# A change to a kernel

A Trainium2 kernel in raw Bass. Each change is traced through the code before it is run; then its result is given, and at the end why.

## The inputs

From the reference program:

~~~python
D_MODEL = 1024
BATCH = 1
SEQ = 512
DEPTH = 2
NORM_EPS = 1e-6
PLE_DIM = 256
D_FF = 2816
FFN_HALF = 0.5
BRANCH_WIDTH = D_MODEL // 2
N_BRANCHES = 3
MASK_VALUE = -1e30
ATTN_HEAD_DIM = 64
ATTN_HEADS = BRANCH_WIDTH // ATTN_HEAD_DIM
ATTN_KV_HEADS = ATTN_HEADS // 4
ATTN_GROUP = ATTN_HEADS // ATTN_KV_HEADS
WINDOW = 128
ATTN_BLOCK = 128
ATTN_SCALE = ATTN_HEAD_DIM ** -0.5
ATTN_IN = (ATTN_HEADS + 2 * ATTN_KV_HEADS) * ATTN_HEAD_DIM
RWKV_HEAD_DIM = 64
RWKV_HEADS = BRANCH_WIDTH // RWKV_HEAD_DIM
RWKV_W_RANK = 64
RWKV_A_RANK = 64
RWKV_G_RANK = 128
RWKV_GN_EPS = 64e-5
RWKV_DECAY_SCALE = math.exp(-0.5)
RWKV_WIDTHS = (BRANCH_WIDTH, BRANCH_WIDTH, BRANCH_WIDTH, RWKV_W_RANK, RWKV_A_RANK, RWKV_G_RANK)
RWKV_OFFSETS = tuple(int(o) for o in np.cumsum(RWKV_WIDTHS)[:-1])
RWKV_IN = sum(RWKV_WIDTHS)
HGRN_KEY_DIM = 128
HGRN_HEADS = BRANCH_WIDTH // HGRN_KEY_DIM
HGRN_VAL_DIM = BRANCH_WIDTH // HGRN_HEADS
HGRN_CHUNK = 64
HGRN_IN = 4 * BRANCH_WIDTH
~~~

The reference program's inputs, by name, type and shape:

~~~text
x: float32 [1, 512, 1024]
p: float32 [2, 1, 512, 256]
ffn1_norm: float32 [2, 1024]
ffn1_w_gate: float32 [2, 1024, 2816]
ffn1_w_up: float32 [2, 1024, 2816]
ffn1_w_down: float32 [2, 2816, 1024]
mix_norm: float32 [2, 1024]
w_in: float32 [2, 1024, 7680]
attn_sinks: float32 [2, 8]
rwkv_mu: float32 [2, 1792]
rwkv_w0: float32 [2, 512]
rwkv_w_up: float32 [2, 64, 512]
rwkv_a0: float32 [2, 512]
rwkv_a_up: float32 [2, 64, 512]
rwkv_g_up: float32 [2, 128, 512]
rwkv_k_k: float32 [2, 512]
rwkv_k_a: float32 [2, 512]
rwkv_r_k: float32 [2, 8, 64]
rwkv_ln_w: float32 [2, 512]
rwkv_ln_b: float32 [2, 512]
hgrn_lb: float32 [2, 512]
hgrn_norm: float32 [2, 128]
w_branch: float32 [2, 3, 512, 1024]
w_o: float32 [2, 1024, 1024]
ffn2_norm: float32 [2, 1024]
ffn2_w_gate: float32 [2, 1024, 2816]
ffn2_w_up: float32 [2, 1024, 2816]
ffn2_w_down: float32 [2, 2816, 1024]
ple_norm: float32 [2, 1024]
ple_w_gate: float32 [2, 1024, 1024]
ple_w_proj: float32 [2, 256, 1024]
final_norm: float32 [1024]
~~~

## The kernel

This version passes the check below. Parts that the changes do not touch are left out, as marked.

~~~python
from contextlib import ExitStack
import numpy as np
import concourse.bass as bass
from concourse import mybir
F32 = mybir.dt.float32
F32R = mybir.dt.float32r
I32 = mybir.dt.int32
ALU = mybir.AluOpType
ACT = mybir.ActivationFunctionType
AX = mybir.AxisListType
P = 128
SEQ = 512
# ... lines 13 to 16 left out
KD = D // P
# ... lines 18 to 20 left out
HD = 64
C = SEQ // HD
PAIRS = 4
# ... lines 24 to 30 left out
Z_Q, Z_K, Z_V = 0, 4, 5
Z_R, Z_RK, Z_RV, Z_WA, Z_G = 6, 10, 14, 18, 19
Z_HQ, Z_HF, Z_HI, Z_HO = 20, 24, 28, 32
Z_GATE, Z_TILES = 36, 60
Y_A, Y_B, Y_C = 0, 4, 8
W_BUF = KD * P
class Signal:
    def __init__(self, sem, ahead=1):
        self.sem, self.ahead = sem, ahead
    def at(self, n):
        return n + self.ahead
class Turns:
# ... lines 43 to 47 left out
    def nth(self, layer, section, lap, k=1):
        return layer * self.total + lap * self.per[section] + (self.base[section] + k)
SECTIONS = [("f1a_up", HALF_TILES[0], 1, (1, 1)), ("f1a_down", 4, 2, (1, 1)), ("f1b_up", HALF_TILES[1], 1, (1, 1)), ("f1b_down", 4, 2, (1, 1)),
            ("in_ab", 10, 1, (1, 1)), ("in_c", 4, 2, (1, 1, 1, 1)), ("in_gates", 4, 3, (2, 2, 1, 1)),
            ("merge", 4, 3, (1, 1, 1, 1, 1, 1)), ("w_o", 4, 1, (1, 1)),
# ... lines 53 to 77 left out
           "bonus_g"]
RW_DVE = (["dk", "k", "dr", "r", "dv", "v", "cs", "ka", "kp", "rk", "kmax", "krs", "kk", "b", "kq", "bh", "bonus", "kh",
           "NT_0", "NT_1", "X_0", "X_1", "A2T_0", "A2T_1"]
          + [f"{w}{l}_{h}" for l in _LV[:-1] for w in ("T", "XT", "X") for h in (0, 1)]
          + [f"{w}{LEVELS - 2}_{h}" for w in ("T", "XT") for h in (0, 1)]
          + ["B1T_0", "B1T_1", "B2T_0", "B2T_1", "R2", "M00", "M01", "M10", "MT"] + [f"Z{c}" for c in range(1, C)]
# ... lines 84 to 90 stand in the diff
HG_DVE = (["fl", "f", "bsum"] + [f"{x}_{j}" for j in (0, 1) for x in ("m0", "m1", "mx", "max")]
          + [f"{x}_{j}" for j in (0, 1) for x in ("den", "rec", "probs")] + ["d0", "d1"]
          + [x for l in range(LEVELS) for x in (f"d{l + 2}" if l + 2 < LEVELS else ("qb", "dend")[l + 2 - LEVELS], f"att{l}")]
          + ["S1", f"att{LEVELS}", "S2", "S3", "orec", "on", "y"])
LY_DVE = ["zero", "mt_zero", "dwa", "wa", "dg", "g", "att_zero"]
LY_ACT = ["tanh", "sigmoid", "lora_wa", "lora_g", "k00", "k01", "k10", "k11", "v"]
LY_PE = ["v"]
MASK_STEPS = 53
def step(table, n, name):
    return n * len(table) + (table.index(name) + 1)
def pe_mark(ins, signal, table, name, order):
    order.append(name)
    return ins.then_inc(signal.sem, 1)
def build_trunk(nc, d, out):
    ctx = ExitStack()
    with ctx:
        def sb(name, shape, dt=F32, scope=ctx):
            return scope.enter_context(nc.sbuf_tensor(name, shape, dt))
        def signal(name, ahead=1):
            return Signal(ctx.enter_context(nc.semaphore(name)), ahead)
# ... lines 111 to 131 left out
        before = sb("before", [P, P])
# ... lines 133 to 138 left out
        eye64 = sb("eye64", [P, HD])
        sinks = sb("sinks", [P, DEPTH * 8])
        lb = sb("lb", [P, DEPTH * PAIRS])
# ... lines 142 to 187 left out
        y_ = cs
# ... lines 189 to 195 left out
        zq = sb("zq", [P, SEQ], F32, hg)
        qs = sb("qs", [P, SEQ], F32, hg)
# ... lines 198 to 201 left out
        hz = sb("hz", [P, 4, SEQ], F32, hg)
        fg = sb("fg", [P, SEQ], F32, hg)
        logf = sb("logf", [P, SEQ], F32, hg)
# ... lines 205 to 207 left out
        hog = sb("hog", [P, SEQ], F32, hg)
# ... lines 209 to 216 left out
        ho = sb("ho", [P, SEQ], F32, hg)
# ... lines 218 to 254 left out
        yd = nc.dram_tensor("y_scratch", (12, P, SEQ), F32, kind="Internal").ap()
# ... lines 256 to 295 left out
        hz_in = dma_signal("hz_in")
        zq_in = dma_signal("zq_in")
        ya_out, yb_out, yc_out = dma_signal("ya_out"), dma_signal("yb_out"), dma_signal("yc_out")
# ... lines 299 to 309 left out
        w_dve = signal("rwkv_vector", len(RW_DVE))
        h_pe = signal("hgrn_products", len(HG_PE))
        h_act = signal("hgrn_scalar", len(HG_ACT))
        h_pool = signal("hgrn_pool", len(HG_POOL))
        h_dve = signal("hgrn_vector", len(HG_DVE))
# ... lines 315 to 330 left out
        def kview(w, k0, nk):
            return w[k0 * P:(k0 + nk) * P, :].rearrange("(k p) n -> p k n", p=P)
        block = ctx.enter_context(nc.Block())
        @block.sync
        def _(sp):
            for L in range(DEPTH):
                for name, n in ROWS:
                    src = d[name][L] if name != "rwkv_r_k" else d[name][L].rearrange("h k -> (h k)")
                    sp.dma_start(rows[COL[name]:COL[name] + n, L, :],
                                 src.rearrange("(r c) -> r c", c=P)).then_inc(rows_in, 16)
                sp.dma_start(rows[LAYER_COLS:LAYER_COLS + 8, L, :],
                             d["final_norm"].rearrange("(r c) -> r c", c=P)).then_inc(rows_in, 16)
            sp.dma_start(sinks[:], d["attn_sinks"].rearrange("l h -> (l h)").partition_broadcast(P)).then_inc(sinks_in, 16)
            sp.dma_start(xin[:], d["x"][0].rearrange("(t p) c -> p t c", p=P)).then_inc(x_in, 16)
            def load(L, section, lap, k, slot, src, n):
                use = SLOT.nth(L, section, lap, k)
                dst = wraw[:, slot, 0:n].rearrange("p (k c) -> p k c", c=P)
                before = sp.snap(w_lo[slot].at(use - 1))
                sp.wait_ge(w_lo[slot].sem, before)
                sp.dma_start(dst, src).then_inc(landed[slot], 16)
            def ffn_loads(L, f):
                tile0 = 0
                for half, tiles in zip("ab", HALF_TILES):
                    with sp.Fori(0, tiles) as j:
                        cols_j = bass.ds(sp.snap(j * P + tile0 * P), P)
# ... lines 356 to 358 left out
                    with sp.Fori(0, KD // 2) as lap:
                        for i in range(2):
                            cols_m = bass.ds(sp.snap(lap * (2 * P) + i * P), P)
                            for s in (0, 1):
                                load(L, f"f{f}{half}_down", lap, i + 1, s,
                                     kview(d[f"ffn{f}_w_down"][L], tile0 + s * nk, nk)[:, :, cols_m], nk * P)
                    tile0 += tiles
            def mixer_loads(L):
                win = kview(d["w_in"][L], 0, KD)
                def in_tile(section, lap, q, tile):
                    load(L, section, lap, q // 2 + 1, q % 2, win[:, :, bass.ds(tile * P if isinstance(tile, int) else sp.snap(tile * P), P)], W_BUF)
                for q in range(2):
                    in_tile("in_ab", 0, q, Z_WA + q)
                with sp.Fori(1, 10) as lap:
                    for q in range(2):
                        in_tile("in_ab", lap, q, lap * 2 + (q - 2))
                sp.wait_ge(used[1].sem, used[1].at(SLOT.nth(L, "f1b_down", 3, 2)))
                for dst, src in ((lora_wa[0:64, :], d["rwkv_w_up"]), (lora_wa[64:P, :], d["rwkv_a_up"]), (lora_g[:], d["rwkv_g_up"])):
                    sp.dma_start(dst[:, 0:WIDTH], src[L]).then_inc(lora_in, 16)
                    sp.dma_start(dst[:, WIDTH:WIDTH + P], src[L][:, 0:P]).then_inc(lora_in, 16)
# ... lines 379 to 387 stand in the diff
                        load(L, "merge", lap, q // 2 + 1, q % 2, kview(d["w_branch"][L, q % 3], 0, PAIRS)[:, :, cols_m], PAIRS * P)
                with sp.Fori(0, KD // 2) as lap:
                    for q in range(2):
                        cols_m = bass.ds(sp.snap(lap * (2 * P) + q * P), P)
                        load(L, "w_o", lap, 1, q, kview(d["w_o"][L], 0, KD)[:, :, cols_m], W_BUF)
            with sp.Fori(0, DEPTH) as L:
                ffn_loads(L, 1)
                mixer_loads(L)
                ffn_loads(L, 2)
                sp.wait_ge(used[1].sem, used[1].at(SLOT.nth(L, "f2b_down", 3, 2)))
                sp.dma_start(praw[:], d["p"][L, 0].rearrange("(t p) c -> p t c", p=P)).then_inc(p_in, 16)
                with sp.Fori(0, KD // 2) as lap:
                    for i in range(2):
                        cols_m = bass.ds(sp.snap(lap * (2 * P) + i * P), P)
                        load(L, "ple", lap, i + 1, 0, kview(d["ple_w_gate"][L], 0, KD)[:, :, cols_m], W_BUF)
                        load(L, "ple", lap, i + 1, 1, kview(d["ple_w_proj"][L], 0, 2)[:, :, cols_m], 2 * P)
            for t in range(TT):
                sp.wait_ge(out_copied.sem, 2 * t + 2)
                sp.dma_start(out[0, t * P:(t + 1) * P, :], fout[:, t, :]).then_inc(stored, 16)
            sp.wait_ge(stored, 16 * TT)
        @block.tensor
        def _(pe):
            for s in (*used, n_sum, p_turned, w_pe, h_pe, l_pe):
                pe.sem_inc(s.sem, s.ahead)
# ... lines 412 to 427 left out
            def chunk(L, section, lap, k, slot, nk, hi, lo, k0, b, first, last, between=None, event=None,
                      span=None):
                use = SLOT.nth(L, section, lap, k)
                k_from, k_to = span or (0, nk)
                if k_from == 0:
                    pe.wait_ge(w_lo[slot].sem, w_lo[slot].at(use))
                for i in range(k_from, k_to):
# ... lines 435 to 438 left out
                    pe.matmul(bank[b][:], wh, hi[:, k0 + i, :], start=first and i == 0, stop=False)
                    pe.matmul(bank[b][:], wh, lo[:, k0 + i, :], start=False, stop=False)
                    mm = pe.matmul(bank[b][:], wl, hi[:, k0 + i, :], start=False, stop=last and i == nk - 1)
# ... lines 442 to 445 left out
            def bank_free(L, section, lap, b, k=1):
                pe.wait_ge(read[b].sem, read[b].at(BANK[b].nth(L, section, lap, k) - 1))
# ... lines 448 to 469 left out
            def in_tile(L, section, lap, q, b, k=1, between=None, event=None, span=None):
                if span is None or span[0] == 0:
                    bank_free(L, section, lap, b, k)
                chunk(L, section, lap, q // 2 + 1, q % 2, KD, ghi, glo, 0, b, True, True, between, event, span)
            def rwkv_lap(L, lap):
# ... lines 475 to 477 left out
                G = lambda q, k0, k1, between=None: in_tile(L, "in_c", lap, q, q, 1, between, None, (k0, k1))
                W = lambda sig, table, name: pe.wait_ge(sig.sem, sig.at(step(table, n, name)))
# ... lines 480 to 484 left out
                pe.wait_ge(l_act.sem, l_act.at(step(LY_ACT, L, "lora_g")))
                pe.wait_ge(w_pool.sem, w_pool.at(step(RW_POOL, n - 1, "lora_g")))
                pe.wait_ge(w_dve.sem, w_dve.at(step(RW_DVE, n - 1, "yc")))
                pe.wait_ge(w_act.sem, w_act.at(step(RW_ACT, n - 1, "y_sd")))
# ... lines 489 to 567 left out
                W(w_dve, RW_DVE, "B1T_1")
                W(w_dve, RW_DVE, "B2T_0")
                for h in range(2):
                    for t in range(TT):
                        mm = pe.matmul(bank[6][h * HD:(h + 1) * HD, t * P:(t + 1) * P], PG[:, h, t, 0:HD], NT[:, h, t, :],
                                       start=True, stop=True)
                done(mm, "R2")
                for par in range(2):
                    b = bank[7] if par == 0 else bank[4]
                    tok = slice(par * 64, par * 64 + 64)
                    for h in range(2):
                        hc = slice(h * HD, (h + 1) * HD)
                        for t in range(TT):
                            pe.matmul(b[hc, t * HD:(t + 1) * HD], PG[tok, h, t, 0:HD], b_tok[tok, t, hc], start=True, stop=True)
                            o = b[hc, (TT + t) * HD:(TT + t + 1) * HD]
                            pe.matmul(o, k_tok[tok, t, hc], v_tok[tok, t, hc], start=True, stop=False)
                            mm = pe.matmul(o, b_tok[tok, t, hc], PG[tok, h, t, HD:P], start=False, stop=True)
                    done(mm, f"state_{par}")
                W(w_dve, RW_DVE, "B2T_1")
                W(w_dve, RW_DVE, "MT")
                def state_step(i):
                    c = i + 1
                    if c <= C - 2:
                        W(w_dve, RW_DVE, f"Z{c}")
                        done(pe.matmul(bank[5][:, c * HD:(c + 1) * HD], MT[:, c, :], Z[:, c, :], start=True, stop=True), f"Z{c + 1}")
                G(3, 1, 8, state_step)
                W(w_dve, RW_DVE, f"Z{C - 1}")
                W(w_dve, RW_DVE, "R2")
                for h, b in ((0, bank[6]), (1, bank[4])):
                    hc = slice(h * HD, (h + 1) * HD)
                    for t in range(TT):
                        o = b[hc, t * P:(t + 1) * P]
                        pe.matmul(o, v_tok[:, t, hc], X[:, h, t, :], start=True, stop=False)
                        for c in (2 * t, 2 * t + 1):
                            if c:
                                pe.matmul(b[hc, c * HD:(c + 1) * HD], Z[hc, c, :], r_[hc, c * HD:(c + 1) * HD],
                                          start=False, stop=False)
                        mm = pe.matmul(o, PG[:, h, t, HD:P], NT[:, h, t, :], start=False, stop=True)
                    done(mm, f"y_{h}")
                W(w_dve, RW_DVE, "y_1")
                W(w_act, RW_ACT, "y_0")
                done(pe.matmul(bank[5][:], head_ones[:], y_[:], start=True, stop=True), "mean")
                W(w_act, RW_ACT, "y_sq")
                done(pe.matmul(bank[6][:], head_ones[:], tmp[:], start=True, stop=True), "var")
                assert order == RW_PE, order
            def hgrn_lap(L, lap):
                n = pe.snap(L * PAIRS + lap)
# ... lines 615 to 623 stand in the diff
                    jr = slice(j * 64, j * 64 + 64)
                    for t in range(TT):
                        o = bank[4 + 2 * j + t // 2]
                        for half in range(2):
                            kb = max(t - 1 + half, 0)
                            c0 = (t % 2) * 2 * P + half * P
                            mm = pe.matmul(o[:, c0:c0 + P], qs[jr, t * P:(t + 1) * P], kcur[jr, kb * P:(kb + 1) * P],
# ... lines 631 to 633 left out
                G(1)
                for j in range(2):
                    W(h_dve, HG_DVE, f"probs_{j}")
# ... lines 637 to 642 left out
                G(2)
                for j in range(2):
                    W(h_act, HG_ACT, f"probT_{j}1")
# ... lines 646 to 651 left out
                for t in range(TT):
                    mm = pe.transpose(bank[5][:, t * P:(t + 1) * P], hz[:, 2, t * P:(t + 1) * P], ident[:])
                done(mm, "hv")
                for l in range(LEVELS + 1):
                    W(h_pool, HG_POOL, f"qk{min(l, LEVELS - 1)}")
                    if l >= 2:
                        W(h_dve, HG_DVE, f"att{l - 2}")
                    b = bank[6 + l % 2]
                    for t in range(TT):
                        c = slice(t * P, (t + 1) * P)
                        if l < LEVELS:
                            mm = pe.matmul(b[:, c], qk[:, l % 2, c], qk[:, l % 2, c], start=True, stop=True)
# ... lines 664 to 671 stand in the diff
                    mm = pe.transpose(bank[4][:, t * P:(t + 1) * P], dd[:, 1, t * P:(t + 1) * P], ident[:])
                done(mm, "hk")
                W(h_act, HG_ACT, "hk_tok")
                for t in range(TT - 1):
                    mm = pe.matmul(bank[5][:, t * P:(t + 1) * P], hk_tok[:, t, :], hv_tok[:, t, :], start=True, stop=True)
                done(mm, "dS")
                G(5)
                W(h_dve, HG_DVE, "S3")
                for t in range(TT):
                    c = slice(t * P, (t + 1) * P)
# ... lines 682 to 685 left out
                W(h_act, HG_ACT, "o_sq")
                done(pe.matmul(bank[7][:], ones[:], hsq[:], start=True, stop=True), "o_norm")
                assert order == HG_PE, order
            def mixer(L):
                in_tile(L, "in_ab", 0, 0, 0, event=4 * L + 1)
                norm(4 * L + 1)
                in_tile(L, "in_ab", 0, 1, 1)
                with pe.Fori(1, 10) as lap:
                    for q in range(2):
                        in_tile(L, "in_ab", lap, q, q)
                with pe.Fori(0, PAIRS) as lap:
                    rwkv_lap(L, lap)
                pe.wait_ge(kv_in, 32 * L + 32)
                pe.wait_ge(w_dve.sem, w_dve.at(step(RW_DVE, 4 * L + 3, "y_1")))
# ... lines 700 to 702 left out
                with pe.Fori(0, PAIRS) as lap:
                    hgrn_lap(L, lap)
                with pe.Fori(0, KD // 2) as lap:
                    for q in range(6):
                        pe.wait_ge(m_lo.sem, m_lo.at(12 * L + PAIRS * (q % 3 + 1)))
                        bank_free(L, "merge", lap, q)
                        chunk(L, "merge", lap, q // 2 + 1, q % 2, PAIRS, yhi, ylo, (q % 3) * PAIRS, q, True, True)
# ... lines 710 to 749 left out
        def _(act):
            for s in (*w_hi, g_hi, g_sq, n_rms, f_sig, f_hi, p_hi, p_sig, w_act, h_act, l_act, m_hi, m_sig, m_mhi):
                act.sem_inc(s.sem, s.ahead)
            act.wait_ge(const.sem, 3)
            for i, sem in enumerate((*stage_out, ya_out, yb_out, yc_out)):
                act.dma_start(primer[i], ident[:]).then_inc(sem, 16)
            def convert(L, section, lap, k, slot, n=W_BUF):
# ... lines 757 to 759 left out
                act.activation(whi[:, slot, 0:n], wraw[:, slot, 0:n], ACT.Copy).then_inc(w_hi[slot].sem, 1)
            def prep(e, m, i, gain, hi):
                n = 8 * e + m + 1
                act.wait_ge(g_sum.sem, g_sum.at(n - 2))
                act.activation(hi[:, m, :], x[:, m, :], ACT.Copy, scale=gain).then_inc(g_hi.sem, 1)
                act.activation(xsq[:, i, :], x[:, m, :], ACT.Square).then_inc(g_sq.sem, 1)
            def norm(e):
                act.wait_ge(n_sum.sem, n_sum.at(e + 1))
                act.wait_ge(n_rstd.sem, n_rstd.at(e))
                act.activation(rstd[:], bank[7][:], ACT.Sqrt, scale=1.0 / D, bias=eps_col[:, 0:1]).then_inc(n_rms.sem, 1)
# ... lines 770 to 772 left out
            act.activation(lb[:, PAIRS:2 * PAIRS], lb_rest[:, 0:PAIRS], ACT.Sigmoid).then_inc(lb_sig.sem, 1)
# ... lines 774 to 778 left out
            def ffn(L, f, event, next_gain):
                done = L * (2 * sum(HALF_TILES)) + (f - 1) * sum(HALF_TILES)
                for half, tiles in zip("ab", HALF_TILES):
# ... lines 782 to 784 left out
                    with act.Fori(0, tiles) as j:
# ... lines 786 to 792 left out
                        act.activation(hhi[:, j, :], h[:], ACT.Copy).then_inc(f_hi.sem, 1)
# ... lines 794 to 803 left out
            def send(L, section, lap, b, tile, k=1):
                act.wait_ge(read[b].sem, read[b].at(BANK[b].nth(L, section, lap, k)))
                tile = tile if isinstance(tile, int) else act.snap(tile)
                act.dma_start(zd[bass.ds(tile, 1), :, :].rearrange("a p c -> p (a c)"), stage[:, b, :])\
                   .then_inc(stage_out[b], 16)
            def fetch(dst, tile, sem):
                tile = tile if isinstance(tile, int) else act.snap(tile)
                act.dma_start(dst, zd[bass.ds(tile, 1), :, :].rearrange("a p c -> p (a c)")).then_inc(sem, 16)
            def ahead(L, section, lap, q, n=W_BUF):
                convert(L, section, lap, (q + 1) // 2 + 1, (q + 1) % 2, n)
            def rwkv_lap(L, lap):
# ... lines 815 to 817 left out
                W = lambda sig, table, name, back=0: act.wait_ge(sig.sem, sig.at(step(table, n - back, name)))
# ... lines 819 to 825 left out
                W(w_dve, RW_DVE, "y", 1)
                done(act.activation(g_[:], bank[6][:], ACT.Copy), "g")
                done(act.activation(lw_g[:], bank[6][:], ACT.Copy, scale=col("rwkv_ln_w")), "lw_g")
                W(w_dve, RW_DVE, "yn", 1)
                W(w_dve, RW_DVE, "k")
                done(act.activation(kk[:], k_[:], ACT.Copy, scale=col("rwkv_k_k")), "kk_raw")
                done(act.activation(tmp[:], k_[:], ACT.Square, scale=col("rwkv_k_k")), "kk_sq")
                W(w_dve, RW_DVE, "v")
                for i, z0 in enumerate((Z_R, Z_RK, Z_RV)):
                    fetch(zr[:, i, 1:SEQ + 1], lap + (z0 + 1), rkv_in)
                W(w_dve, RW_DVE, "kmax")
                done(act.activation(tmp[:], tmp[:], ACT.Sqrt), "kk_root")
                W(w_dve, RW_DVE, "cs")
                done(act.activation(dec[:], cs[:], ACT.Exp, scale=-DECAY), "dec")
                done(act.activation(inc[:], cs[:], ACT.Exp, scale=DECAY), "inc")
                ahead(L, "in_c", lap, 1)
                W(w_dve, RW_DVE, "kk")
                first = lambda t: t[:].rearrange("p (c s) -> p c s", s=HD)[:, :, 0]
                done(act.activation(first(kq), first(kk), ACT.Copy), "kq0")
                W(w_pe, RW_PE, "turn_v")
                done(act.activation(v_tok[:], bank[6][:].rearrange("p (t c) -> p t c", t=TT), ACT.Copy), "v_tok")
                ahead(L, "in_c", lap, 2)
                W(w_pe, RW_PE, "turn_kq")
                done(act.activation(rhs[:, :, :, 0, :], bank[7][:].rearrange("p (t h c) -> p t h c", t=TT, h=2),
                                    ACT.Copy, scale=-1.0), "kq_tok")
                W(w_pe, RW_PE, "turn_bh")
                done(act.activation(b_tok[:], bank[4][:].rearrange("p (t c) -> p t c", t=TT), ACT.Copy), "b_tok")
                W(w_pe, RW_PE, "turn_kh")
                done(act.activation(k_tok[:], bank[5][:].rearrange("p (t c) -> p t c", t=TT), ACT.Copy), "k_tok")
                W(w_pe, RW_PE, "A2v")
                done(act.activation(rhs[:, :, :, 1, :], bank[4][:].rearrange("p (h t c) -> p t h c", t=TT, h=2),
                                    ACT.Copy), "A2v_tok")
                send(L, "in_c", lap, 0, lap * 4 + Z_HQ)
                send(L, "in_c", lap, 1, lap * 4 + (Z_HQ + 1))
                for h in range(2):
                    W(w_pe, RW_PE, f"PG_{h}")
                    done(act.activation(PG[:, h, :, :], bank[4 + h][:].rearrange("p (t c) -> p t c", t=TT), ACT.Copy), f"PG_{h}")
                ahead(L, "in_c", lap, 3)
                for par, b in ((0, bank[7]), (1, bank[4])):
                    W(w_pe, RW_PE, f"state_{par}")
                    done(act.activation(NZ[:].rearrange("p (t a) c -> p a t c", a=2)[:, par, :, :],
                                        b[:, TT * HD:2 * TT * HD].rearrange("p (t c) -> p t c", t=TT), ACT.Copy), f"NZ_{par}")
                W(w_dve, RW_DVE, "bonus")
                done(act.activation(bonus[:], bonus[:], ACT.Identity, bias=col("rwkv_ln_b")), "bonus_b")
                send(L, "in_c", lap, 2, lap * 4 + (Z_HQ + 2))
                send(L, "in_c", lap, 3, lap * 4 + (Z_HQ + 3))
                W(w_pe, RW_PE, "y_0")
                done(act.activation(y_[0:HD, :], bank[6][0:HD, :], ACT.Copy), "y_0")
                W(w_dve, RW_DVE, "yc")
# ... lines 875 to 882 stand in the diff
                order = []
                done = lambda ins, name: pe_mark(ins, h_act, HG_ACT, name, order)
# ... lines 885 to 903 stand in the diff
                act.wait_ge(sinks_in, 16)
                for j in range(2):
                    sink = sinks[:, bass.ds(act.snap(n * 2 + j), 1)]
                    W(h_dve, HG_DVE, f"max_{j}")
                    for t in range(TT):
                        ins = act.activation(sc[:, j, t, :], sc[:, j, t, :], ACT.Exp, bias=small[:, j, 1, t:t + 1],
# ... lines 910 to 912 left out
                ahead(L, "in_gates", lap, 1)
                send(L, "in_gates", lap, 0, lap * 6 + Z_GATE)
                for j in range(2):
                    for g in range(2):
                        W(h_pe, HG_PE, f"probT_{j}{g}")
                        done(act.activation(pT_[:, j, 2 * g:2 * g + 2, :, :].rearrange("p t a c -> p (t a c)"),
                                            bank[4 + 2 * j + g][:], ACT.Copy), f"probT_{j}{g}")
                send(L, "in_gates", lap, 1, lap * 6 + (Z_GATE + 1))
                ahead(L, "in_gates", lap, 2)
                act.wait_ge(ya_out, 16 * n + 16)
                W(h_pe, HG_PE, "att")
                done(act.activation(yatt[:], bank[4][:], ACT.Copy), "yatt")
                W(h_pe, HG_PE, "hv")
                done(act.activation(hv_tok[:], tokens(bank[5][:]), ACT.Copy), "hv_tok")
# ... lines 927 to 932 stand in the diff
                    m = 1 << l
                    half = lambda t: t[:, l % 2, :].rearrange("p (b a m) -> p b a m", a=2, m=m)
                    W(h_dve, HG_DVE, f"d{l}")
                    if l >= 2:
                        W(h_pool, HG_POOL, f"qk{l - 2}")
                    act.activation(half(ex)[:, :, 0, :], half(dd)[:, :, 0, :], ACT.Exp, scale=-1.0)
                    done(act.activation(half(ex)[:, :, 1, :], half(dd)[:, :, 1, :], ACT.Exp), f"ex{l}")
                    if l in (2, 5):
                        ahead(L, "in_gates", lap, l // 3 + 3)
                W(h_dve, HG_DVE, "dend")
                W(h_pool, HG_POOL, f"qk{LEVELS - 1}")
                done(act.activation(ex[:, 1, :], dd[:, 1, :], ACT.Exp, scale=-1.0), "ed")
                send(L, "in_gates", lap, 3, lap * 6 + (Z_GATE + 3))
                send(L, "in_gates", lap, 0, lap * 6 + (Z_GATE + 4), 2)
                W(h_pe, HG_PE, "hk")
                done(act.activation(hk_tok[:], tokens(bank[4][:]), ACT.Copy), "hk_tok")
                ahead(L, "in_gates", lap, 5)
                send(L, "in_gates", lap, 1, lap * 6 + (Z_GATE + 5), 2)
                W(h_pe, HG_PE, "o")
                act.wait_ge(yc_out, 16 * n + 16)
                done(act.activation(ho[:], bank[6][:], ACT.Copy), "o")
# ... lines 954 to 961 stand in the diff
                def in_lap(lap, tile):
                    for q in range(2):
                        ahead(L, "in_ab", lap, q)
                        send(L, "in_ab", lap, q, tile + q)
                in_lap(0, Z_WA)
                act.wait_ge(l_dve.sem, l_dve.at(step(LY_DVE, L, "mt_zero")))
                for b in range(2):
                    act.wait_ge(stage_out[b], 16 * STAGE[b].nth(L, "in_ab", 0) + 16)
                fetch(zr[:, 0, 1:SEQ + 1], Z_WA, wag_in)
                fetch(zr[:, 1, 1:SEQ + 1], Z_G, wag_in)
                with act.Fori(1, 5) as lap:
                    in_lap(lap, act.snap(lap * 2 - 2))
                act.wait_ge(l_dve.sem, l_dve.at(step(LY_DVE, L, "g")))
# ... lines 975 to 981 left out
                act.activation(lwa[:], lora_wa[:, 0:P], ACT.Copy).then_inc(l_act.sem, 1)
                act.activation(lg[:], lora_g[:, 0:P], ACT.Copy).then_inc(l_act.sem, 1)
                act.wait_ge(l_dve.sem, l_dve.at(step(LY_DVE, L, "g")))
                for i, z0 in enumerate((Z_R, Z_RK, Z_RV)):
                    fetch(zr[:, i, 1:SEQ + 1], z0, rkv_in)
                with act.Fori(0, PAIRS) as lap:
                    rwkv_lap(L, lap)
                act.wait_ge(rkv_in, 48 * (5 * L) + 5 * 48)
                act.wait_ge(yb_out, 16 * (4 * L) + (64 + 16))
                for b in range(4):
# ... lines 992 to 997 stand in the diff
                        act.activation(krep[r * 64:r * 64 + 64, kv, :], kvraw[kv * 64:kv * 64 + 64, 0, :], ACT.Copy)\
                           .then_inc(l_act.sem, 1)
                act.wait_ge(l_pe.sem, l_pe.at(step(LY_PE, L, "v")))
                act.activation(vtok2[:].rearrange("p k t c -> p t k c"), bank[4][:].rearrange("p (t k c) -> p t k c", t=TT, k=2),
# ... lines 1002 to 1007 stand in the diff
                    act.wait_ge(sem, 16 * (4 * L) + (64 + 16))
                gate_view = zd[Z_GATE:Z_TILES, :, :].rearrange("(b m) p c -> m p b c", b=3)
                def gate_fetch(m, i):
                    src = gate_view[bass.ds(act.snap(m), 1), :, :, :] if not isinstance(m, int) else gate_view[m:m + 1, :, :, :]
                    act.dma_start(gates[:, i, :, :], src.rearrange("a p b c -> p (a b) c")).then_inc(gates_in[i], 16)
                gate_fetch(0, 0)
                gate_fetch(1, 1)
                with act.Fori(0, 12 // Y_RAW) as lap:
                    for i in range(Y_RAW):
                        act.wait_ge(m_lo.sem, m_lo.at(12 * L + Y_RAW * lap + (i + 1 - Y_RAW)))
                        tile = act.snap(lap * Y_RAW + i)
                        act.dma_start(yraw[:, i, :], yd[bass.ds(tile, 1), :, :].rearrange("a p c -> p (a c)")).then_inc(y_in[i], 16)
                    for i in range(Y_RAW):
                        act.wait_ge(y_in[i], 16 * (12 // Y_RAW * L + lap) + 16)
                        act.activation(yhi[:, bass.ds(act.snap(lap * Y_RAW + i), 1), :].rearrange("p a c -> p (a c)"), yraw[:, i, :],
                                       ACT.Copy).then_inc(m_hi.sem, 1)
# ... lines 1024 to 1027 left out
                def merge_lap(lap, last):
                    for i in range(2):
                        u = 8 * L + 2 * lap + i + 1
                        ahead(L, "merge", lap, 3 * i, PAIRS * P)
                        ahead(L, "merge", lap, 3 * i + 1, PAIRS * P)
                        if not (last and i):
                            gate_sigmoid(4 * L + lap + (i + 1), 1 - i)
                        ahead(L, "merge", lap, 3 * i + 2, W_BUF if i else PAIRS * P)
                        act.wait_ge(m_sum.sem, m_sum.at(u))
                        act.activation(mhi[:, bass.ds(act.snap(lap * 2 + i), 1), :].rearrange("p a c -> p (a c)") if not last
                                       else mhi[:, lap * 2 + i, :], acc[:, 0, :], ACT.Copy).then_inc(m_mhi.sem, 1)
# ... lines 1039 to 1043 left out
                with act.Fori(0, KD // 2) as lap:
                    for q in range(2):
                        ahead(L, "w_o", lap, q)
                        act.wait_ge(read[q].sem, read[q].at(BANK[q].nth(L, "w_o", lap)))
                        m = act.snap(lap * 2 + q)
                        prep(4 * L + 2, m, q, lc[:, bass.ds(act.snap(m + COL["ffn2_norm"]), 1)], ghi)
            with act.Fori(0, DEPTH) as L:
# ... lines 1051 to 1055 left out
                for m in range(2):
                    act.wait_ge(p_copied.sem, p_copied.at(2 * L + m + 1))
                    act.activation(phi[:, m, :], pT[:, m, :], ACT.Copy).then_inc(p_hi.sem, 1)
# ... lines 1059 to 1076 left out
        def _(pool):
            for s in (g_sum, f_act, f_lo, p_lo, w_pool, h_pool, m_mlo):
                pool.sem_inc(s.sem, s.ahead)
# ... lines 1080 to 1178 left out
            def rwkv_lap(L, lap):
# ... lines 1180 to 1182 left out
                W = lambda sig, table, name, back=0: pool.wait_ge(sig.sem, sig.at(step(table, n - back, name)))
# ... lines 1184 to 1210 left out
            def hgrn_lap(L, lap):
# ... lines 1212 to 1214 left out
                W = lambda sig, table, name, back=0: pool.wait_ge(sig.sem, sig.at(step(table, n - back, name)))
                kv = pool.snap(lap // 2)
                pool.wait_ge(l_act.sem, l_act.at(step(LY_ACT, L, "v")))
# ... lines 1218 to 1226 left out
                done(pool.tensor_tensor(hog[:], hog[:], hz[:, 3, :], ALU.mult), "hog")
# ... lines 1228 to 1273 left out
        def _(dve):
            for s in (*w_lo, g_lo, m_lo, *read, n_rstd, f_h, p_copied, p_mul, p_add, w_dve, h_dve, l_dve, m_sum, acc_step):
                dve.sem_inc(s.sem, s.ahead)
# ... lines 1277 to 1288 left out
            def split(L, section, lap, k, slot, n=W_BUF):
                use = SLOT.nth(L, section, lap, k)
# ... lines 1291 to 1293 left out
            def ahead(L, section, lap, q, n=W_BUF):
                split(L, section, lap, (q + 1) // 2 + 1, (q + 1) % 2, n)
# ... lines 1296 to 1299 left out
            def take(L, e, section, lap, b, slot, k, out_ap):
                dve.wait_ge(n_rstd.sem, n_rstd.at(e + 1))
                dve.wait_ge(used[slot].sem, used[slot].at(SLOT.nth(L, section, lap, k)))
                dve.tensor_tensor(out_ap, bank[b][:], rstd[:], ALU.mult).then_inc(read[b].sem, 1)
            def ffn(L, f, event, next_gain):
                done = L * (2 * sum(HALF_TILES)) + (f - 1) * sum(HALF_TILES)
                for half, tiles in zip("ab", HALF_TILES):
# ... lines 1307 to 1321 left out
                    with dve.Fori(0, KD // 2) as lap:
                        for i in range(2):
# ... lines 1324 to 1330 left out
                            if half == "b":
                                prep(event + 1, m, lc[:, bass.ds(dve.snap(m + next_gain), 1)], ghi, glo)
                    done = done + tiles
            dve.wait_ge(cols_ready.sem, 1)
            lbc = lambda L: cols[:, L * LAYER_COLS + COL["hgrn_lb"]:L * LAYER_COLS + COL["hgrn_lb"] + PAIRS]
            dve.memset(lb[:, 0:PAIRS], 0.0).then_inc(lb_step.sem, 1)
            dve.tensor_tensor(lb_rest[:, 0:PAIRS], lbc(1), lbc(0), ALU.subtract).then_inc(lb_step.sem, 1)
            dve.wait_ge(lb_sig.sem, 1)
# ... lines 1339 to 1346 stand in the diff
            def rwkv_lap(L, lap):
                n = dve.snap(L * PAIRS + lap)
                order = []
                done = lambda ins, name: pe_mark(ins, w_dve, RW_DVE, name, order)
                W = lambda sig, table, name, back=0: dve.wait_ge(sig.sem, sig.at(step(table, n - back, name)))
                mine = lambda name: W(w_dve, RW_DVE, name)
                col = lambda name, i=0: lc[:, bass.ds(dve.snap(lap + (COL[name] + i)), 1)]
                chunks = lambda ap: ap.rearrange("p (c s) -> p c s", s=HD)
                tiles = lambda ap: ap.rearrange("p (t c) -> p t c", t=TT)
                bc = lambda m: m.unsqueeze(1).broadcast_to([P, TT, P])
                ahead(L, "in_c", lap, 0)
# ... lines 1358 to 1367 left out
                dve.wait_ge(yb_out, 16 * n + 16)
# ... lines 1369 to 1378 left out
                stage_take(L, "in_c", lap, 0, 0)
                W(w_act, RW_ACT, "kk_root")
                done(dve.reciprocal(tmp[:], tmp[:]), "krs")
                ahead(L, "in_c", lap, 1)
# ... lines 1383 to 1388 left out
                done(dve.tensor_tensor(chunks(kq[:])[:, :, 1:HD], chunks(kk[:])[:, :, 1:HD], chunks(dec[:])[:, :, 0:HD - 1],
                                       ALU.mult), "kq")
                last = chunks(dec[:])[:, :, HD - 1:HD].broadcast_to([P, C, HD])
# ... lines 1392 to 1456 left out
            def hgrn_lap(L, lap):
# ... lines 1458 to 1460 left out
                W = lambda sig, table, name, back=0: dve.wait_ge(sig.sem, sig.at(step(table, n - back, name)))
# ... lines 1462 to 1485 left out
                stage_take(L, "in_gates", lap, 1, 1)
                for j in range(2):
                    W(h_act, HG_ACT, f"esink_{j}")
# ... lines 1489 to 1494 left out
                stage_take(L, "in_gates", lap, 2, 2)
                def rel(l):
                    m = 1 << l
                    blocks = lambda ap: ap.rearrange("p (b s) -> p b s", s=2 * m)
                    if l >= 2:
                        W(h_act, HG_ACT, f"ex{l - 2}")
# ... lines 1501 to 1506 left out
                def place(l, between):
# ... lines 1508 to 1510 left out
                    dve.wait_ge(l_dve.sem, l_dve.at(step(LY_DVE, L, "att_zero")))
# ... lines 1512 to 1516 left out
                def from_state():
                    W(h_act, HG_ACT, "eb")
                    done(dve.tensor_tensor(qb[:], hq[:], logf[:], ALU.mult), "qb")
                def to_state():
                    W(h_act, HG_ACT, f"ex{LEVELS - 2}")
                    by_tile = lambda ap: ap.rearrange("p (b s) -> p b s", s=P)
                    done(dve.tensor_tensor(by_tile(dd[:, 1, :]), by_tile(bsum[:]),
                                           by_tile(bsum[:])[:, :, P - 1:P].broadcast_to([P, TT, P]), ALU.subtract), "dend")
                def first_state():
                    W(h_pe, HG_PE, "dS")
                    done(dve.tensor_copy(S[:, 1, :], bank[5][:, 0:P]), "S1")
# ... lines 1528 to 1541 stand in the diff
                mine("orec")
                done(dve.tensor_tensor(ho[:], ho[:], hsq[:], ALU.mult), "on")
                mine("on")
                done(dve.scalar_tensor_tensor(ho[:], ho[:], lc[:, COL["hgrn_norm"]:COL["hgrn_norm"] + 1], hog[:],
                                              ALU.mult, ALU.mult), "y")
                assert order == HG_DVE, order
            def mixer(L):
                norm(4 * L + 1)
                mark = lambda ins: ins.then_inc(l_dve.sem, 1)
                mine = lambda name: dve.wait_ge(l_dve.sem, l_dve.at(step(LY_DVE, L, name)))
                def in_lap(lap):
                    for q in range(2):
                        stage_take(L, "in_ab", lap, q, q)
# ... lines 1555 to 1560 left out
                for i, (dst, name) in enumerate(((xwa, "wa"), (xgs, "g"))):
# ... lines 1562 to 1570 left out
                with dve.Fori(0, PAIRS) as lap:
                    rwkv_lap(L, lap)
                dve.wait_ge(w_act.sem, w_act.at(step(RW_ACT, 4 * L + 3, "y_sd")))
                mark(dve.memset(attT[:], 0.0))
                with dve.Fori(0, PAIRS) as lap:
                    hgrn_lap(L, lap)
                with dve.Fori(0, 12 // Y_RAW) as lap:
                    for i in range(Y_RAW):
                        dve.wait_ge(m_hi.sem, m_hi.at(12 * L + Y_RAW * lap + (i + 1)))
                        tile = bass.ds(dve.snap(lap * Y_RAW + i), 1)
# ... lines 1581 to 1583 left out
                with dve.Fori(0, KD // 2) as lap:
                    for i in range(2):
                        u = 8 * L + 2 * lap + (i + 1)
                        for br in range(3):
                            q = 3 * i + br
                            ahead(L, "merge", lap, q, W_BUF if q == 5 else PAIRS * P)
                            dve.wait_ge(used[q % 2].sem, used[q % 2].at(SLOT.nth(L, "merge", lap, q // 2 + 1)))
# ... lines 1591 to 1596 left out
                            dve.wait_ge(read[q].sem, read[q].at(BANK[q].nth(L, "merge", lap)))
# ... lines 1598 to 1668 left out
~~~

## The check

Each version is built for the chip and then run in the instruction-level simulator with its race detector on. The run must end, and the outputs must be finite and agree with the reference within bounds. A version can fail by a data race, a semaphore race, a deadlock, NaN or inf, wrong values, a read of memory that it has not written, or a refusal by the build. The simulator fills memory that was never written with NaN and refuses most reads of bytes that still belong to an earlier tile.

## Change 1, to the kernel above

~~~diff
--- before.py
+++ after.py
@@ -84,7 +84,7 @@
           + ["y_1", "yc", "yrs", "yn", "yg", "y"])
 HG_PE = (["scores_00", "scores_01", "scores_10", "scores_11", "probT_00", "probT_01", "probT_10", "probT_11", "att", "hv"]
          + [f"att{l}" for l in range(LEVELS + 1)] + ["hk", "dS", "o", "o_norm"])
-HG_ACT = (["sig_f", "sig_q", "sig_o", "qs", "logf", "exp_0", "esink_0", "exp_1", "esink_1"]
+HG_ACT = (["qs", "sig_f", "sig_q", "sig_o", "logf", "exp_0", "esink_0", "exp_1", "esink_1"]
           + ["probT_00", "probT_01", "probT_10", "probT_11", "yatt", "hv_tok"]
           + [f"ex{l}" for l in range(LEVELS - 2)] + ["eb", f"ex{LEVELS - 2}", f"ex{LEVELS - 1}", "ed", "hk_tok", "o", "o_sq", "o_sd"])
 HG_POOL = ["kcur", "vcur", "key", "hq", "hog"] + [f"qk{l}" for l in range(LEVELS)] + ["kd"]
@@ -379,9 +379,13 @@
                 with sp.Fori(0, PAIRS) as lap:
                     for q in range(4):
                         in_tile("in_c", lap, q, lap * 4 + (Z_HQ + q))
+                    sp.wait_ge(w_dve.sem, w_dve.at(step(RW_DVE, sp.snap(L * PAIRS + lap), "y")))
+                    sp.dma_start(yd[bass.ds(sp.snap(lap + Y_B), 1), :, :].rearrange("a p c -> p (a c)"), y_[:]).then_inc(yb_out, 16)
                 with sp.Fori(0, PAIRS) as lap:
                     for q in range(6):
                         in_tile("in_gates", lap, q, lap * 6 + (Z_GATE + q))
+                    sp.wait_ge(h_dve.sem, h_dve.at(step(HG_DVE, sp.snap(L * PAIRS + lap), "y")))
+                    sp.dma_start(yd[bass.ds(sp.snap(lap + Y_C), 1), :, :].rearrange("a p c -> p (a c)"), ho[:]).then_inc(yc_out, 16)
                 with sp.Fori(0, KD // 2) as lap:
                     for q in range(6):
                         cols_m = bass.ds(sp.snap(lap * (2 * P) + (q // 3) * P), P)
@@ -615,9 +619,9 @@
                 order = []
                 done = lambda ins, name: pe_mark(ins, h_pe, HG_PE, name, order)
                 W = lambda sig, table, name: pe.wait_ge(sig.sem, sig.at(step(table, n, name)))
-                G = lambda q: in_tile(L, "in_gates", lap, q, q % 4, q // 4 + 1)
+                G = lambda q, k0=0, k1=KD: in_tile(L, "in_gates", lap, q, q % 4, q // 4 + 1, span=(k0, k1))
+                G(0)
                 pe.wait_ge(h_act.sem, h_act.at(step(HG_ACT, n - 1, "o_sd")))
-                G(0)
                 W(h_act, HG_ACT, "qs")
                 W(h_pool, HG_POOL, "vcur")
                 for j in range(2):
@@ -664,8 +668,7 @@
                         else:
                             mm = pe.matmul(b[:, c], key[:, c], hq[:, c], start=True, stop=True)
                     done(mm, f"att{l}")
-                    if l in (2, 5):
-                        G(l // 3 + 3)
+                    G(3 + l // 4, l % 4 * 2, l % 4 * 2 + 2)
                 W(h_pool, HG_POOL, "kd")
                 W(h_act, HG_ACT, "yatt")
                 for t in range(TT):
@@ -875,8 +878,6 @@
                 done(act.activation(tmp[:], y_[:], ACT.Square), "y_sq")
                 W(w_pe, RW_PE, "var")
                 done(act.activation(tmp[:], bank[6][:], ACT.Sqrt, scale=1.0 / HD, bias=gn_eps[:, 0:1]), "y_sd")
-                W(w_dve, RW_DVE, "y")
-                act.dma_start(yd[bass.ds(act.snap(lap + Y_B), 1), :, :].rearrange("a p c -> p (a c)"), y_[:]).then_inc(yb_out, 16)
                 assert order == RW_ACT, order
             def hgrn_lap(L, lap):
                 n = act.snap(L * PAIRS + lap)
@@ -885,19 +886,15 @@
                 W = lambda sig, table, name, back=0: act.wait_ge(sig.sem, sig.at(step(table, n - back, name)))
                 tokens = lambda ap: ap.rearrange("p (t c) -> p t c", t=TT)
                 W(h_pe, HG_PE, "hv", 1)
-                W(h_pool, HG_POOL, "hog", 1)
-                for i, z0 in enumerate((Z_HQ, Z_HF, Z_HI, Z_HO)):
-                    fetch(hz[:, i, :], lap + z0, hz_in)
-                fetch(zq[:], lap + Z_Q, zq_in)
-                act.wait_ge(hz_in, 64 * n + 64)
+                act.wait_ge(zq_in, 16 * (n + L) + 16)
+                done(act.activation(qs[:], zq[:], ACT.Copy, scale=HD ** -0.5), "qs")
+                act.wait_ge(hz_in, 64 * (n + L) + 64)
                 done(act.activation(fg[:], hz[:, 1, :], ACT.Sigmoid), "sig_f")
                 W(h_pe, HG_PE, f"att{LEVELS}", 1)
                 W(h_pool, HG_POOL, "kd", 1)
                 done(act.activation(hq[:], hz[:, 0, :], ACT.Sigmoid), "sig_q")
                 W(h_dve, HG_DVE, "y", 1)
                 done(act.activation(hog[:], hz[:, 3, :], ACT.Sigmoid), "sig_o")
-                act.wait_ge(zq_in, 16 * n + 16)
-                done(act.activation(qs[:], zq[:], ACT.Copy, scale=HD ** -0.5), "qs")
                 ahead(L, "in_gates", lap, 0)
                 W(h_dve, HG_DVE, "f")
                 done(act.activation(logf[:], fg[:], ACT.Ln), "logf")
@@ -927,6 +924,11 @@
                 act.wait_ge(h_act.sem, h_act.at(step(HG_ACT, n, "yatt")))
                 act.dma_start(yd[bass.ds(act.snap(lap + Y_A), 1), :, :].rearrange("a p c -> p (a c)"), yatt[:]).then_inc(ya_out, 16)
                 send(L, "in_gates", lap, 2, lap * 6 + (Z_GATE + 2))
+                W(h_act, HG_ACT, "sig_o")
+                W(h_pool, HG_POOL, "hog")
+                for i, z0 in enumerate((Z_HQ, Z_HF, Z_HI, Z_HO)):
+                    fetch(hz[:, i, :], lap + (z0 + 1), hz_in)
+                fetch(zq[:], lap + (Z_Q + 1), zq_in)
                 for l in range(LEVELS):
                     if l == LEVELS - 2:
                         done(act.activation(logf[:], bsum[:], ACT.Exp), "eb")
@@ -954,8 +956,6 @@
                 done(act.activation(hsq[:], bank[6][:], ACT.Square), "o_sq")
                 W(h_pe, HG_PE, "o_norm")
                 done(act.activation(hsq[:], bank[7][:], ACT.Sqrt, scale=1.0 / P, bias=eps_col[:, 0:1]), "o_sd")
-                W(h_dve, HG_DVE, "y")
-                act.dma_start(yd[bass.ds(act.snap(lap + Y_C), 1), :, :].rearrange("a p c -> p (a c)"), ho[:]).then_inc(yc_out, 16)
                 assert order == HG_ACT, order
             def mixer(L):
                 norm(4 * L + 1)
@@ -992,6 +992,9 @@
                     act.wait_ge(stage_out[b], 16 * STAGE[b].nth(L, "in_c", 3) + 16)
                 fetch(kvraw[:, 0, :], Z_K, kv_in)
                 fetch(kvraw[:, 1, :], Z_V, kv_in)
+                fetch(zq[:], Z_Q, zq_in)
+                for i, z0 in enumerate((Z_HQ, Z_HF, Z_HI, Z_HO)):
+                    fetch(hz[:, i, :], z0, hz_in)
                 act.wait_ge(kv_in, 32 * L + 32)
                 for kv in range(2):
                     for r in range(2):
@@ -1002,6 +1005,8 @@
                                ACT.Copy).then_inc(l_act.sem, 1)
                 with act.Fori(0, PAIRS) as lap:
                     hgrn_lap(L, lap)
+                act.wait_ge(hz_in, 64 * (5 * L) + 5 * 64)
+                act.wait_ge(zq_in, 16 * (5 * L) + 5 * 16)
                 for b in range(4):
                     act.wait_ge(stage_out[b], 16 * STAGE[b].nth(L, "in_gates", 3, 2 if b < 2 else 1) + 16)
                 for sem in (ya_out, yb_out, yc_out):
@@ -1339,8 +1344,8 @@
             dve.tensor_scalar(lb[:, PAIRS:2 * PAIRS], lb[:, PAIRS:2 * PAIRS], 1.0 - 1e-6, None, ALU.min).then_inc(lb_step.sem, 1)
             dve.wait_ge(lb_step.sem, 3)
             dve.tensor_scalar(lb_rest[:], lb[:], -1.0, 1.0, ALU.mult, ALU.add).then_inc(lb_ready.sem, 1)
-            def stage_take(L, section, lap, q, b, k=1):
-                if section != "in_c":
+            def stage_take(L, section, lap, q, b, k=1, split_before=False):
+                if section != "in_c" and not split_before:
                     ahead(L, section, lap, q)
                 dve.wait_ge(stage_out[b], 16 * STAGE[b].nth(L, section, lap, k))
                 take(L, 4 * L + 1, section, lap, b, q % 2, q // 2 + 1, stage[:, b, :])
@@ -1528,14 +1533,17 @@
                 rel(0)
                 rel(1)
                 for l in range(LEVELS):
-                    if l in (3, 6):
-                        stage_take(L, "in_gates", lap, l // 3 + 2, (l // 3 + 2) % 4, (l // 3 + 2) // 4 + 1)
+                    if l == 4:
+                        stage_take(L, "in_gates", lap, 3, 3)
+                    if l == 6:
+                        ahead(L, "in_gates", lap, 4)
                     place(l, (lambda: rel(l + 2)) if l < LEVELS - 2 else from_state if l == LEVELS - 2 else to_state)
                 place(LEVELS, first_state)
                 for t in (2, 3):
                     mine(f"S{t - 1}")
                     done(dve.scalar_tensor_tensor(S[:, t, :], S[:, t - 1, :], logf[:, t * P - 1:t * P], bank[5][:, (t - 1) * P:t * P],
                                                   ALU.mult, ALU.add), f"S{t}")
+                stage_take(L, "in_gates", lap, 4, 0, 2, split_before=True)
                 stage_take(L, "in_gates", lap, 5, 1, 2)
                 W(h_act, HG_ACT, "o_sd")
                 done(dve.reciprocal(hsq[:], hsq[:]), "orec")
~~~

### Trace

1. The hunks, in order.
 - `HG_ACT`: "qs" moves from fourth to first place.
 - SP: the `y_`→`yd` store (`yb_out`) moves into the in_c load loop, and the `ho`→`yd` store (`yc_out`) into the in_gates load loop, each behind a wait for DVE "y".
 - PE head of `hgrn_lap`: `G` takes a span, and `G(0)` moves above the wait for the previous "o_sd".
 - PE levels: `G(3 + l // 4, l % 4 * 2, l % 4 * 2 + 2)` spreads tiles 3 and 4 (banks 3 and 0) over the levels.
 - ACT `rwkv_lap`: the wait for "y" and the store go.
 - ACT `hgrn_lap` head: the hz/zq fetches go, the counts become `n + L`, and "qs" comes first.
 - ACT after `yatt`: next-lap fetches into `hz` and `zq`.
 - ACT tail of `hgrn_lap`: the wait for "y" and the store go.
 - ACT `mixer`: first fetches before the laps, drain waits after them.
 - DVE: `stage_take` gets `split_before`; take 3 moves to level 4, `ahead(4)` goes to level 6, and take 4 follows "S3".

2. Order of `HG_ACT`. The code now issues qs, sig_f, sig_q, sig_o, then logf, as the new table lists them. `step` counts agree.

3. Counts of the prefetch. One layer issues one set in `mixer` and four in the laps, so five sets: 5·64 on `hz_in` and 5·16 on `zq_in`. With n = 4L + lap, `64 * (n + L) + 64` is 64·(5L + lap + 1). Values: L=0 lap 0 gives 64, lap 2 gives 192, L=1 lap 3 gives 576. Before the next layer the drain asks for 320 (L=0) or 640 (L=1). The next set is issued only after the full previous count, so no later increments can fill an earlier wait.

4. Does the prefetch overwrite `hz` or `zq` while they are read? The wait for "sig_o" covers this engine's reads in qs, sig_f, sig_q and sig_o. "hog" covers Pool's printed read of `hz[:, 3]` and earlier Pool steps. PE's transposes of `hz[:, 2]` are covered by `W(h_pe, HG_PE, "hv")` just before `hv_tok`. Those printed reads close. Any DVE read in the omitted lines is unseen.

5. The last trip, lap 3, fetches tiles 24, 28, 32, 36 and zq tile 4. Tile 36 is `Z_GATE`, sent in lap 0. DVE's second take on bank 0 waits for that store's `stage_out[0]`, and ACT's following `send(..., 2)` waits for `read[0]`, so the write precedes this read. The values are not used.

6. First fetches in `mixer`. `zq` and `hz` are in the `hg` scope, perhaps over RWKV bytes. ACT has first waited for `yb_out` at 64L + 80, which needs all four "y" stores of the layer to finish. The primer gives 16 and the four stores 64, so L=0 asks for exactly 80.

7. The stores on SP: is `yb_out` free of mixed increments? DVE waits for `16 * n + 16` before finishing lap n, so the primer lands before the first SP store. `yc_out` has the same shape through ACT's wait before "o".

8. Can SP afford to wait there? In in_c, SP issues q = 0..3 of lap 0 and then stops at `w_dve.at(step(RW_DVE, ..., "y"))`. Lap 1's tile 0 is loaded only afterwards. Who needs that tile? ACT's `ahead(L, "in_c", lap, 3)` calls `convert(..., (3 + 1) // 2 + 1, 4 % 2)`, meaning k = 3, slot 0. in_c has two uses per slot and lap, so `nth(L, "in_c", 0, 3)` equals `nth(L, "in_c", 1, 1)`: lap 1's tile 0.

9. That `ahead` stands before "NZ_0", "bonus_b", "y_0", "y_sq" and "y_sd" in ACT's stream. DVE's "yrs", "yn", "yg" and "y" follow ACT's root. PE itself waits for "y_0" before "mean" and for "y_sq" before "var". So ACT needs a load that SP issues after DVE "y", and DVE "y" needs ACT. The wait inside `convert` is in omitted lines 757-759, but its printed line reads `wraw[:, slot, 0:n]`, whose only ordering with the load is `landed[slot]`. The cycle closes in layer 0, lap 0, if that wait is there. A convert without it would read unloaded weights.

10. The in_gates loop has the same shape. ACT's `ahead(L, "in_gates", lap, 5)` is before "o", and DVE's `stage_take(..., 5, 1, 2)` begins with `ahead` for tile 6, the next lap's tile 0, before DVE's "y". SP loads that only after "y".

11. PE spans. `att7` implies LEVELS = 7 (128-token tiles), so l = 0..7 gives tile 3 spans 0-2 to 6-8 at l = 0..3 and tile 4 at l = 4..7. DVE's take 3 at level 4 splits tile 4 in its `ahead(3)`, which PE needs at l = 4. PE's tile 3 is finished at l = 3, and att3 needs only DVE's att1. No cycle here.

12. Take 4 now stands after "S3". DVE's `first_state` waits for `W(h_pe, HG_PE, "dS")`. PE's "dS" comes after `W(h_act, HG_ACT, "hk_tok")`. ACT issues "hk_tok" after `send(L, "in_gates", lap, 0, lap * 6 + (Z_GATE + 4), 2)`, and `send` first waits for `read[0]` at `nth(L, "in_gates", lap, 2)`, which is take 4's increment. Thus take 4 → dS → hk_tok → send → take 4. All four links are printed. It is a second cycle, certain in the first HGRN lap and independent of step 9.

13. PE's early `G(0)`. `bank_free` and `w_lo` guard bank 0 and slot 0; the "o_sd" wait still precedes the scores in banks 4 to 7. Closed.

14. Ranking. The forecast is a hang: the SP wait placed before the next lap's loads stops ACT in the first RWKV lap. Even if that were avoided, the take-4 ring stops the first HGRN lap on every schedule. No printed line shows an earlier race or refusal.

Verdict before the run: it deadlocks (chance of passing: 3 in 100).

### Result

The version deadlocked.

~~~text
DeadlockException: Deadlock detected!
simulate(): machine quiescent with 13 timeline(s) still parked — deadlock:
  Core 0: SP waits for DVE, DVE waits for ACT, ACT waits for SP.
  The program has branches, so an instruction said to be still to come may never run.
  Core 0: SP is stuck at I-7726 (FusedRegOps, just before kernel.py:383): rwkv_vector (Sem172) is 130 and must be >= 148. DVE I-6325 (TensorTensor, kernel.py:1368) adds 1 on each pass of its loop, and DVE is stuck in that loop at I-6594; 73 more instructions would add to it.
  Core 0: DVE is stuck at I-6594 (TensorTensor, kernel.py:1297): chunk_hi0 (Sem102) is 51 and must be >= 52. ACT I-3385 (Activation, kernel.py:763) adds 1 on each pass of its loop, and ACT is stuck in that loop at I-3953; 30 more instructions would add to it.
  Core 0: ACT is stuck at I-3953 (EventSemaphore, just before kernel.py:763): chunk_landed0 (Sem100) is 800 and must be >= 816. SP I-109 (DMACopy, kernel.py:350) adds 16 on e
~~~

## Trying a fix

Steps 8 and 9 found it: SP holds `rwkv_vector` at 130 of 148, DVE `chunk_hi0` at 51 of 52, ACT `chunk_landed0` at 800 of 816; the SP entry's tail is cut. Loads q 0 and 1 of the following lap must precede each store's wait, in in_gates too (step 10). Step 12's ring needs "hk_tok" before the send.

~~~diff
--- before.py
+++ after.py
@@ -377,18 +377,38 @@
                     sp.dma_start(dst[:, 0:WIDTH], src[L]).then_inc(lora_in, 16)
                     sp.dma_start(dst[:, WIDTH:WIDTH + P], src[L][:, 0:P]).then_inc(lora_in, 16)
-                with sp.Fori(0, PAIRS) as lap:
-                    for q in range(4):
+                def c_tiles(lap, q0, q1):
+                    for q in range(q0, q1):
                         in_tile("in_c", lap, q, lap * 4 + (Z_HQ + q))
-                    sp.wait_ge(w_dve.sem, w_dve.at(step(RW_DVE, sp.snap(L * PAIRS + lap), "y")))
-                    sp.dma_start(yd[bass.ds(sp.snap(lap + Y_B), 1), :, :].rearrange("a p c -> p (a c)"), y_[:]).then_inc(yb_out, 16)
-                with sp.Fori(0, PAIRS) as lap:
-                    for q in range(6):
+                def gate_tiles(lap, q0, q1):
+                    for q in range(q0, q1):
                         in_tile("in_gates", lap, q, lap * 6 + (Z_GATE + q))
-                    sp.wait_ge(h_dve.sem, h_dve.at(step(HG_DVE, sp.snap(L * PAIRS + lap), "y")))
-                    sp.dma_start(yd[bass.ds(sp.snap(lap + Y_C), 1), :, :].rearrange("a p c -> p (a c)"), ho[:]).then_inc(yc_out, 16)
-                with sp.Fori(0, KD // 2) as lap:
-                    for q in range(6):
-                        cols_m = bass.ds(sp.snap(lap * (2 * P) + (q // 3) * P), P)
+                def merge_tiles(lap, q0, q1):
+                    for q in range(q0, q1):
+                        c0 = lap * (2 * P) + (q // 3) * P
+                        cols_m = bass.ds(c0 if isinstance(c0, int) else sp.snap(c0), P)
                         load(L, "merge", lap, q // 2 + 1, q % 2, kview(d["w_branch"][L, q % 3], 0, PAIRS)[:, :, cols_m], PAIRS * P)
+                def store_y(sig, table, before_lap, y0, src, sem):
+                    n = sp.snap(L * PAIRS + before_lap - 1)
+                    sp.wait_ge(sig.sem, sig.at(step(table, n, "y")))
+                    tile = before_lap + (y0 - 1)
+                    tile = tile if isinstance(tile, int) else sp.snap(tile)
+                    sp.dma_start(yd[bass.ds(tile, 1), :, :].rearrange("a p c -> p (a c)"), src[:]).then_inc(sem, 16)
+                c_tiles(0, 0, 4)
+                with sp.Fori(1, PAIRS) as lap:
+                    c_tiles(lap, 0, 2)
+                    store_y(w_dve, RW_DVE, lap, Y_B, y_, yb_out)
+                    c_tiles(lap, 2, 4)
+                gate_tiles(0, 0, 2)
+                store_y(w_dve, RW_DVE, PAIRS, Y_B, y_, yb_out)
+                gate_tiles(0, 2, 6)
+                with sp.Fori(1, PAIRS) as lap:
+                    gate_tiles(lap, 0, 2)
+                    store_y(h_dve, HG_DVE, lap, Y_C, ho, yc_out)
+                    gate_tiles(lap, 2, 6)
+                merge_tiles(0, 0, 2)
+                store_y(h_dve, HG_DVE, PAIRS, Y_C, ho, yc_out)
+                merge_tiles(0, 2, 6)
+                with sp.Fori(1, KD // 2) as lap:
+                    merge_tiles(lap, 0, 6)
                 with sp.Fori(0, KD // 2) as lap:
                     for q in range(2):
@@ -946,7 +966,7 @@
                 done(act.activation(ex[:, 1, :], dd[:, 1, :], ACT.Exp, scale=-1.0), "ed")
                 send(L, "in_gates", lap, 3, lap * 6 + (Z_GATE + 3))
-                send(L, "in_gates", lap, 0, lap * 6 + (Z_GATE + 4), 2)
                 W(h_pe, HG_PE, "hk")
                 done(act.activation(hk_tok[:], tokens(bank[4][:]), ACT.Copy), "hk_tok")
+                send(L, "in_gates", lap, 0, lap * 6 + (Z_GATE + 4), 2)
                 ahead(L, "in_gates", lap, 5)
                 send(L, "in_gates", lap, 1, lap * 6 + (Z_GATE + 5), 2)
~~~

Each "y" wait now follows the following lap's tiles 0 and 1, and each store precedes its tile 2, so ACT's converts proceed and the `yb_out` and `yc_out` waits can be met. Peeling keeps load order and counts. "hk_tok" now comes before the send that needs take 4. Remaining risks are an order hidden in left-out lines, a prefetch overlapping another buffer, and the extra SP code. Chance of passing: 79 in 100.

The patched version passed the check.

The run confirms that the deadlock is gone in the simulator, and the patched version was not run on a chip. The patch cures the fault and keeps the stores on SP. The cause's "Loads q 0 and 1 ... must precede" asks too much: the printed `ahead(L, "in_c", lap, 3)` needs q 0. The patch gives up loading q 2 of a following lap before the store's wait. Nor does step 12's ring need "hk_tok" before the send: take 4 ahead of `first_state`, as before the change, breaks it too. The entry that is cut in the message is ACT's, at the point where it names SP's load; the entry for SP is whole. No run tested the "hk_tok" hunk alone.

## Why change 1 failed

The deciding rule, from the code and the message, is that an in-order stream blocked in a wait issues nothing behind it. Before the change ACT held both y stores, at the end of each lap's code and so behind its own `ahead` calls, and no load on SP stood behind a wait for "y". DVE's take 4 stood at level 6, ahead of `first_state`. The semaphore cycle is in the program itself, so a chip would hang too (not run).

The trace in hindsight. The forecast was right, by the right cause. Steps 8 and 9 decided it; the message settles step 9's doubt about the left-out wait in `convert`, since ACT is stuck on chunk_landed0.

Step 11: "att3 needs only DVE's att1" is false: PE also waits for Pool's "qk3" through `f"qk{min(l, LEVELS - 1)}"`. Also "`att7` implies LEVELS = 7" rests on a left-out line; no "att7" is printed.

Step 10 is not reached by the failing run, but the patched version reorders those loads. Step 12's second ring is not shown by a run: the patched version keeps take 4 after "S3" and lacks the ring because the send moved. Other steps touching left-out lines, such as 4, stay open.

To carry over. When a store with a wait for a lap's last result is moved onto the queue that issues prefetched loads, check whether that result depends, through any engine, on a load issued behind the wait, including at the change of section.
